# A change to a kernel

A Trainium2 kernel in raw Bass. Each change is traced through the code before it is run; then its result is given, and at the end why.

## The inputs

From the reference program:

~~~python
D_MODEL = 1024
BATCH = 1
SEQ = 256
DEPTH = 1
CHUNK = 64
HGRN_HEADS = 4
HGRN_DK = 128
HGRN_DV = 128
HGRN_WIDTH = HGRN_HEADS * HGRN_DK
HGRN_VWIDTH = HGRN_HEADS * HGRN_DV
HGRN_BLOCK = 16
HGRN_F_MIN = 1e-30
MLA_HEADS = 4
MLA_Q_RANK = 256
MLA_KV_RANK = 128
MLA_NOPE = 128
MLA_ROPE = 64
MLA_V = 128
MLA_QK = MLA_NOPE + MLA_ROPE
ROPE_THETA = 10000.0
Q_BLOCK = 128
MASK_VALUE = -1e30
S5_GROUPS = 32
S5_GROUP_CH = 16
S5_STATE = 64
S5_WIDTH = S5_GROUPS * S5_GROUP_CH
S5_DT_MIN = 0.001
S5_DT_MAX = 0.1
LRU_WIDTH = 512
LRU_BLOCKS = 8
LRU_BLOCK_W = LRU_WIDTH // LRU_BLOCKS
LRU_CONV = 4
LRU_C = 8.0
N_BRANCH = 4
BRANCH_WIDTH = 512
N_EXPERTS = 32
TOP_K = 4
EXPERT_FF = 1024
SWIGLU_ALPHA = 1.702
SWIGLU_LIMIT = 7.0
EXPERT_BLOCK = 256
DEEPNORM_ALPHA = (2.0 * DEPTH) ** 0.25
DEEPNORM_BETA = (8.0 * DEPTH) ** -0.25
LN_EPS = 1e-5
RMS_EPS = 1e-6
D_IN = sum(IN_SPLITS)
IN_OFFSETS = tuple(int(v) for v in np.cumsum(IN_SPLITS)[:-1])
~~~

The reference program's inputs, by name, type and shape:

~~~text
x: float32 [1, 256, 1024]
positions: int32 [1, 256]
w_in: float32 [1, 1024, 8128]
b_gate: float32 [1, 4, 1024]
hgrn_lb_logits: float32 [1, 512]
hgrn_norm_w: float32 [1, 512]
mla_q_norm_w: float32 [1, 256]
mla_wq_b: float32 [1, 256, 768]
mla_kv_norm_w: float32 [1, 128]
mla_wkv_b: float32 [1, 128, 1024]
s5_a_re: float32 [1, 32, 64]
s5_a_im: float32 [1, 32, 64]
s5_log_dt: float32 [1, 32]
s5_b_re: float32 [1, 32, 64, 16]
s5_b_im: float32 [1, 32, 64, 16]
s5_c_re: float32 [1, 32, 16, 64]
s5_c_im: float32 [1, 32, 16, 64]
s5_d: float32 [1, 32, 16]
s5_w_glu: float32 [1, 512, 512]
s5_b_glu: float32 [1, 512]
lru_conv_w: float32 [1, 4, 512]
lru_conv_b: float32 [1, 512]
lru_wa: float32 [1, 8, 64, 64]
lru_ba: float32 [1, 512]
lru_wx: float32 [1, 8, 64, 64]
lru_bx: float32 [1, 512]
lru_a_param: float32 [1, 512]
w_branch: float32 [1, 4, 512, 1024]
w_out: float32 [1, 1024, 1024]
ln1_w: float32 [1, 1024]
ln1_b: float32 [1, 1024]
ln2_w: float32 [1, 1024]
ln2_b: float32 [1, 1024]
router_w: float32 [1, 1024, 32]
router_b: float32 [1, 32]
moe_w1: float32 [1, 32, 1024, 2048]
moe_b1: float32 [1, 32, 2048]
moe_w2: float32 [1, 32, 1024, 1024]
moe_b2: float32 [1, 32, 1024]
~~~

## The kernel

This version passes the check below. Parts that the changes do not touch are left out, as marked.

~~~python
from contextlib import ExitStack
import numpy as np
import concourse.bass as bass
from concourse import mybir
ALU = mybir.AluOpType
ACT = mybir.ActivationFunctionType
F32 = mybir.dt.float32
I32 = mybir.dt.int32
U8 = mybir.dt.uint8
U32 = mybir.dt.uint32
X = mybir.AxisListType.X
P = 128
SEQ = 256
D = 1024
KD = D // P
TH = SEQ // P
HEADS = 4
# ... lines 18 to 27 left out
NE = 32
TOPK = 4
FF = 1024
CAP = 64
# ... lines 32 to 35 left out
LIMIT, SWA = 7.0, 1.702
# ... lines 37 to 46 left out
SLOT = 2048
R1 = 8
NU = 6
NW1 = 4
UNIT = 2 * SLOT
DOUBLE = 2 * UNIT
NDBL = 5
ROUND = 5
# ... lines 55 to 72 left out
STREAM = weight_stream()
PROJ = [c for c in STREAM if c[0] in COL]
NPAIR = NE // 2
# ... lines 76 to 79 left out
COMB_BANK = (6, 7, 2, 3)
LOGIT_BANK = (4, 4)
RANK_BANK = (6, 5)
def encoder_layer(nc, A, out, dbg=None):
    with ExitStack() as ctx:
        def sb(name, shape, dt=F32):
            return ctx.enter_context(nc.sbuf_tensor(name, shape, dt))
        def sem(name):
            return ctx.enter_context(nc.semaphore(name))
        banks = ctx.enter_context(nc.psum_tensor("banks", [P, 8, 512], F32))
        bank = [banks[:, i, :] for i in range(8)]
# ... lines 91 to 94 left out
        ident = sb("ident", [P, P])
# ... lines 96 to 104 left out
        iota = sb("iota", [P, SEQ])
# ... lines 106 to 200 left out
        g1, g2, g3 = m(512), m(512), m(512)
        ln_w, ln_b = at(m.o, D), at(m.o + D, D)
        actT = m(4, P)
        y_pair = m(D)
        wselT = m(2, P)
        wsel = m(2, P)
        sel = m(2, 2 * CAP)
        esel = m(CAP)
        logits = m(2, NE)
        wfull, rank = m(2, NE + 1), m(2, NE + 1)
        member = m(2, NE)
        top = m(2, 8)
        b2_all = m(D)
        cmp = at(cmp_at, NITEM, 96)
        wTd = m(2, P)
        rb = m(NE)
        rw = m(KD, NE)
        item_off = m(NITEM)
        item_ef = m(NITEM)
        cand = m(3, 96)
        counts = logits[:, 0, :]
# ... lines 222 to 230 stand in the diff
            s_psum smax_ready sexp_ready p_norm pT_psum pT_ready o_psum o_evac lbe_req lbe_ready lv_ready lv_psum lv_used mask_in hs_clear cross_ready
            ho_psum ho_sq hss_psum yA_ready merge_psum merge_used acc_ready xres_in ln_in sum_ready x_hat_ready cols_in rw_summed rw_const_psum rw_const_ready member_ready counts_ready nmr_ready
            hT_psum hT_act rw_in logit_psum rs_req rs_ready rb_in b_in topexp_req topexp_ready route_ready rank_psum wT_psum wT_ready esel_ready sel_ready sel_first mix_psum xg_first xg_psum xg_part expert_chunk_used gmin_ready sig_ready act_ready at_psum at_ready ypair_vec ypair_act
            wsel_ready wselT_psum wselT_ready comb_psum comb_used ln2_in out_ready out_sent v_chain f_chain a_chain g_chain items_ready spilled reloaded
            """.split()
        S = {n: sem(n) for n in names}
        def v_(name, i=0, n=1):
            return vec[:, VR[name] + i:VR[name] + i + n]
        turn = R1 // 2 - (len(STREAM) - 4)
        slot_of = {c: (i + turn) % R1 for i, c in enumerate(STREAM)}
        assert [slot_of[("wo", i)] for i in range(4)] == [4, 5, 6, 7]
        pieces = 2
        first_in = [sem(f"first_in{i}") for i in range(pieces)]
# ... lines 244 to 276 left out
        def double_source(e, d):
            if d < 2:
                return w1[e, 512 * d:512 * d + 512, :].rearrange("(p k) n -> p (k n)", k=4)
            return w2[e]
        def unit_source(e, c):
            return double_source(e, c // 2)[:, UNIT * (c % 2):UNIT * (c % 2) + UNIT]
        def place(d):
            return (d + NDBL - 1) % NDBL * DOUBLE
        def unit_at(m):
# ... lines 286 to 291 stand in the diff
            def load(e, c):
                sp.dma_start(unit_at(e * NU + c), unit_source(e, c)).then_inc(unit_landed[c], 16)
            def load_half(m):
                sp.dma_start(unit_at(m), unit_source(m // NU, m % NU)).then_inc(double_landed[m // 2 - NU // 2], 16)
            x_rows = A["xT"].rearrange("p (k t) -> p k t", k=KD)
            shape, src = chunk_source(STREAM[0])
            first = slot(slot_of[STREAM[0]], *shape)
            for i in range(pieces):
                ks = slice(KD // pieces * i, KD // pieces * (i + 1))
                sp.dma_start(xT[:, ks, :], x_rows[:, ks, :]).then_inc(first_in[i], 16)
                sp.dma_start(first[:, ks, :], src[:, ks, :]).then_inc(first_in[i], 16)
            for i, c in enumerate(STREAM):
                if i == 0:
                    continue
                if c == ("wo", 0):
                    sp.wait_ge(S["cross_ready"], 1)
                    load(0, 0)
                if i >= R1:
                    sp.wait_ge(S["chunk_used"], i - R1 + 1)
                shape, src = chunk_source(c)
                sp.dma_start(slot(slot_of[c], *shape), src).then_inc(landed[i % R1], 16)
            sp.wait_ge(S["yA_ready"], 2)
            load(0, 1)
            sp.wait_ge(S["chunk_used"], used_up("wb", 1, 1))
            load(0, 2)
            sp.wait_ge(S["chunk_used"], used_up("wb", 0, 1))
            load(0, 3)
            sp.wait_ge(S["acc_ready"], 4)
# ... lines 320 to 322 left out
            sp.wait_ge(S["chunk_used"], used_up("wo", 1))
            load_half(7)
            sp.wait_ge(S["chunk_used"], used_up("wo", 3))
            load_half(8)
            load_half(9)
            for m in range(2 * NDBL, 3 * NU):
                sp.wait_ge(S["expert_chunk_used"], m - 2 * NDBL + 1)
                load_half(m)
            def load_double(p, k):
                sp.wait_ge(S["expert_chunk_used"], p * (2 * NU) + (3 * NU + 2 * k - 2 * NDBL + 2))
                sp.dma_start(store[:, bass.ds(place(p * NU + (3 * NU // 2 + k)), DOUBLE)], double_source(p * 2 + (3 + k // 3), k % 3)).then_inc(double_landed[k], 16)
            with sp.Fori(0, NPAIR - 3) as p:
                for k in range(NU):
# ... lines 336 to 347 stand in the diff
            sp.wait_ge(S["items_ready"], 1)
            n_items = sp.value_load(item_e[0:1, NITEM:NITEM + 1], min_val=0, max_val=NITEM)
            with sp.If(n_items > 0):
                with sp.Fori(0, n_items) as j:
                    e = sp.value_load(item_e[0:1, bass.ds(j, 1)], min_val=0, max_val=NE - 1)
                    for c in range(NU):
                        sp.wait_ge(S["expert_chunk_used"], j * NU + NE * NU)
                        sp.dma_start(unit_at(LAST + c), unit_source(e, c)).then_inc(unit_landed[c], 16)
            sp.wait_ge(S["out_ready"], 1)
            sp.dma_start(out[0][0:P, :], y_acc[:, 0, :]).then_inc(S["out_sent"], 16)
            for dh in range(2):
                sp.wait_ge(S["out_ready"], 2 + dh)
                sp.dma_start(out[0][P:2 * P, 512 * dh:512 * dh + 512], y_acc[:, 1, 512 * dh:512 * dh + 512]).then_inc(S["out_sent"], 16)
            sp.wait_ge(S["out_sent"], 48)
        @block.gpsimd
        def _(pool):
# ... lines 364 to 370 left out
            link(nc.gpsimd.affine_select(out=ident[:, :], in_=ident[:, :], compare_op=ALU.not_equal, fill=1.0,
                                         base=0, pattern=[[-1, P]], channel_multiplier=1))
# ... lines 373 to 375 left out
            nc.gpsimd.iota(iota_i[:, :], pattern=[[1, SEQ]], base=0, channel_multiplier=0).then_inc(S["iota_ready"], 1)
            link(nc.gpsimd.memset(blockmask[:, :], 1.0))
            link(nc.gpsimd.affine_select(out=blockmask[:, :], in_=blockmask[:, :], compare_op=ALU.is_ge, fill=0.0,
                                         base=0, pattern=[[-16, 8]], channel_multiplier=1))
            link(nc.gpsimd.affine_select(out=blockmask[:, :], in_=blockmask[:, :], compare_op=ALU.is_ge, fill=0.0,
                                         base=15, pattern=[[16, 8]], channel_multiplier=-1))
            link(nc.gpsimd.memset(headmask[:, :], 1.0))
            link(nc.gpsimd.affine_select(out=headmask[:, :], in_=headmask[:, :], compare_op=ALU.is_ge, fill=0.0,
                                         base=0, pattern=[[-32, HEADS]], channel_multiplier=1))
            link(nc.gpsimd.affine_select(out=headmask[:, :], in_=headmask[:, :], compare_op=ALU.is_ge, fill=0.0,
                                         base=31, pattern=[[32, HEADS]], channel_multiplier=-1))
            link(nc.gpsimd.memset(earlier[:, :], 1.0))
            nc.gpsimd.affine_select(out=earlier[:, :], in_=earlier[:, :], compare_op=ALU.is_gt, fill=0.0,
                                    base=0, pattern=[[1, P]], channel_multiplier=-1).then_inc(S["const_ready"], 1)
# ... lines 390 to 394 left out
        def _(act):
# ... lines 396 to 403 left out
            for tile_, src in ((wa, "lru_wa"), (wx, "lru_wx")):
                act.dma_start(tile_[:, :, :].rearrange("p a b -> p (a b)"), A[src]).then_inc(S["lru_in"], 16)
# ... lines 406 to 409 left out
            def projected(c):
# ... lines 411 to 413 left out
                act.wait_ge(S["chunk_used"], STREAM.index(c) + 1)
                return bank[i % 2]
            def evac_gate(n):
                b = projected(("gl", n))
                for j in range(2):
                    ins = nc.scalar.activation(merge_gate[:, 2 * n + j, :], b[:, j * SEQ:(j + 1) * SEQ], ACT.Sigmoid,
                                               bias=v_("bgate", 2 * n + j))
# ... lines 421 to 429 left out
            nc.scalar.activation(small[:, 364:368], small[:, 360:364], ACT.Exp, scale=-1.0).then_inc(S["expa_ready"], 1)
# ... lines 431 to 438 left out
            for i in range(2):
                b = projected(("su", i))
                nc.scalar.activation(su[:, 2 * i:2 * i + 2, :].rearrange("p a b -> p (a b)"), b[:, :], ACT.Copy).then_inc(S["proj_evac"], 1)
            for i in range(4):
                act.wait_ge(S["gate_psum"], i + 1)
                nc.scalar.activation(lr_r[:, i, :], bank[3 + i][:, 0:SEQ], ACT.Sigmoid, bias=v_("ba", i)).then_inc(S["gate_act"], 1)
                nc.scalar.activation(lr_i[:, i, :], bank[3 + i][:, SEQ:], ACT.Sigmoid, bias=v_("bx", i)).then_inc(S["gate_act"], 1)
            act.wait_ge(S["sp_ready"], 1)
            act.wait_ge(S["gate_act"], 8)
            for i in range(4):
                nc.scalar.activation(lr_t[:, i, :], lr_r[:, i, :], ACT.Tanh, scale=small[:, 380 + i:381 + i]).then_inc(S["lru_exp"], 1)
                nc.scalar.activation(lx[:, i, 0:SEQ], lr_r[:, i, :], ACT.Exp, scale=small[:, 384 + i:385 + i]).then_inc(S["lru_exp"], 1)
            act.wait_ge(S["lru_exp"], 8)
            for i in range(4):
                nc.scalar.activation(lr_r[:, i, :], lr_r[:, i, :], ACT.Exp, scale=small[:, 376 + i:377 + i]).then_inc(S["lru_exp"], 1)
# ... lines 454 to 457 left out
            nc.scalar.activation(cq_s.rearrange("p a b -> p (a b)"), b[:, :], ACT.Copy).then_inc(S["proj_evac"], 1)
            for i in range(4):
                act.wait_ge(S["prep_psum"], i + 1)
                dst = (bT[:, 0], bT[:, 1], cT[:, 0], cT[:, 1])[i]
                nc.scalar.activation(dst.rearrange("p a b -> p (a b)"), bank[3 + i][:, :], ACT.Copy, scale=-1.0 if i == 3 else 1.0)\
                    .then_inc(S["prep_evac"], 1)
            def trig(q):
                act.wait_ge(S["f_ready"], q + 1)
                s, c = sinT[q % 2].rearrange("p a b -> p (a b)"), cosT[q % 2].rearrange("p a b -> p (a b)")
                nc.scalar.activation(s, s, ACT.Sin, scale=TWO_PI_LOW).then_inc(S["trig_ready"], 1)
                nc.scalar.activation(c, c, ACT.Sin, scale=-TWO_PI_LOW, bias=half_pi[:, 0:1]).then_inc(S["trig_ready"], 1)
# ... lines 469 to 480 left out
            def evac_decay(i):
                b = projected(("hf", i))
                nc.scalar.activation(hg_f[:, 512 * i:512 * i + 512], b[:, :], ACT.Sigmoid)
                nc.scalar.activation(hg_k[:, 512 * i:512 * i + 512], b[:, :], ACT.Sigmoid, scale=-1.0).then_inc(S["proj_evac"], 1)
# ... lines 485 to 489 left out
            nc.scalar.activation(ckv, b[:, 0:SEQ], ACT.Copy).then_inc(S["proj_evac"], 1)
            evac_decay(0)
            root(rst.rearrange("p a b -> p (a b)"), 1)
            for i in range(4):
                if i == 0:
                    act.wait_ge(S["glu_psum"], 1)
                if i == 2:
                    act.wait_ge(S["chunk_used"], STREAM.index(("wglu", 0)) + 1)
# ... lines 498 to 502 left out
            for n in range(6):
                if n < 5:
                    act.wait_ge(S["mla_psum"], n + 1)
                else:
                    act.wait_ge(S["chunk_used"], STREAM.index(("wkv", 0)) + 1)
                dst = (qn[:, 0:2], qn[:, 2:4], kn[:, 0:2], kn[:, 2:4], vv[:, 0], vv[:, 1])[n]
                if n < 4:
                    dst = dst.rearrange("p a b -> p (a b)")
                nc.scalar.activation(dst, bank[(6, 7, 5, 6, 7, 5)[n]][:, :], ACT.Copy).then_inc(S["mla_evac"], 1)
# ... lines 512 to 516 left out
            for n in range(8 + 2):
# ... lines 518 to 524 left out
                if n >= 1 and n - 1 < 8:
# ... lines 526 to 528 left out
                    nc.scalar.activation(probsT[i % 2][:, 0:nk, :].rearrange("p a b -> p (a b)"), bank[5][:, 0:nk * P], ACT.Copy).then_inc(S["pT_ready"], 1)
                if n >= 2 and n % 2 == 1:
                    h = (n - 3) // 2
                    act.wait_ge(S["o_psum"], h + 1)
                    nc.scalar.activation(yT[:, 1, h, :], bank[7][:, 0:SEQ], ACT.Copy).then_inc(S["o_evac"], 1)
# ... lines 534 to 558 left out
            act.dma_start(b2_all[0:NE, :], A["moe_b2"]).then_inc(S["b_in"], 16)
            def x_hat(half):
                for k in range(4):
                    ins = nc.scalar.activation(rows_apart(h_tok[:, half, :], k), every_second(x_res[:, half, :], k), ACT.Identity,
                                               scale=norm1[:, half, 14:15], bias=norm1[:, half, 15:16])
                ins.then_inc(S["x_hat_ready"], 1)
            def turned(r):
# ... lines 566 to 579 left out
            def gathered(g, first=False):
                act.wait_ge(S["xg_first"], g + 1)
                for k in range(KD):
                    if k == 4:
                        act.wait_ge(S["xg_psum"], g + 1)
                    src = first_place(k) if first else bank[2 + k // 4][:, (k % 4) * P:(k % 4 + 1) * P]
                    ins = nc.scalar.activation(xg[:, k, :], src, ACT.Identity,
                                               scale=ln1_cols[:, 2 * KD + k:2 * KD + k + 1], bias=ln1_cols[:, 3 * KD + k:3 * KD + k + 1])
                    if k % 2:
                        ins.then_inc(S["xg_part"], 1)
            def weights(m_):
                act.wait_ge(S["wselT_psum"], m_ + 1)
                nc.scalar.activation(wselT.rearrange("p a b -> p (a b)"), bank[7][:, 0:256], ACT.Copy).then_inc(S["wselT_ready"], 1)
            def expert(n, u, weights_of=None, gather_next=None):
                act.wait_ge(S["gmin_ready"], n + 1)
                nc.scalar.activation(g3, g1, ACT.Sigmoid, scale=SWA).then_inc(S["sig_ready"], 1)
                if weights_of is not None:
                    weights(weights_of)
                act.wait_ge(S["at_psum"], n + 1)
                nc.scalar.activation(actT.rearrange("p a b -> p (a b)"), bank[5][:, :], ACT.Copy).then_inc(S["at_ready"], 1)
                if gather_next is not None:
                    gathered(gather_next)
                act.wait_ge(S["expert_chunk_used"], n * NU + NU)
                nc.scalar.activation(y_pair[64 * u:64 * u + 64, 0:512], bank[4][0:64, :], ACT.Copy).then_inc(S["ypair_act"], 1)
            gathered(0, first=True)
            act.wait_ge(S["topexp_req"], 1)
            for half in range(2):
                nc.scalar.activation(wfull[:, half, 0:NE], logits[:, half, :], ACT.Exp, bias=small[:, 232 + half:233 + half]).then_inc(S["topexp_ready"], 1)
            act.wait_ge(S["wT_psum"], 1)
# ... lines 609 to 619 stand in the diff
                with act.Fori(0, n_items) as j:
                    gathered(j + NPAIR)
                    expert(j + NE, 0, j + NPAIR)
            for half in range(2):
                root(small[:, 314:315], 6 + half)
        @block.tensor
        def _(pe):
            mm = nc.tensor.matmul
            st = [0]
            pj = [0]
            def chunk(c):
                i = st[0]
                assert STREAM[i] == c, (STREAM[i], c)
                st[0] += 1
                pe.wait_ge(landed[i % R1], need[c])
# ... lines 635 to 705 left out
            for i in range(4):
                for q in range(4):
                    src = b_exp[:, i, 4 * q:4 * q + 4, :].rearrange("p a b -> p (a b)") if i < 2 else c_exp[:, i - 2, q, :]
# ... lines 709 to 754 left out
            pe.wait_ge(S["proj_evac"], PROJ.index(("ckv", 0)) + 1)
# ... lines 756 to 831 left out
            for n in range(1, 8):
                level(n - 1)
                scores(n)
                c, part = filler[n]
# ... lines 836 to 899 left out
            def bias(n):
                pe.wait_ge(S["esel_ready"], n + 1)
                for i in range(2):
                    for ct in range(2):
                        r = NE * (2 * i + ct)
                        mm(bank[i][64 * ct:64 * ct + 64, :], esel[r:r + NE, :], b1_all[r:r + NE, :], start=True, stop=False, tile_position=(r, 64 * ct))
# ... lines 906 to 942 left out
            last.then_inc(S["xg_psum"], 1)
            def gather(g, ks, cols=2 * CAP):
                if ks[0] == 0:
                    pe.wait_ge(S["sel_ready"], g + 1)
                for k in ks:
                    for half in range(2):
                        last = mm(bank[2 + k // 4][:, (k % 4) * P:(k % 4) * P + cols], h_tok[:, half, k * P:k * P + P], sel[:, half, 0:cols],
                                  start=half == 0, stop=half == 1)
                    if k == 3:
                        last.then_inc(S["xg_first"], 1)
                    elif k == KD - 1:
                        last.then_inc(S["xg_psum"], 1)
            def add_sum(i):
                half, dh = i // 2, i % 2
                return mm(bank[COMB_BANK[i]][:, :], ident[:, :], y_acc[:, half, 512 * dh:512 * dh + 512], start=True, stop=False)
            def first_unit(c):
                pe.wait_ge(unit_landed[c], 16)
# ... lines 960 to 972 stand in the diff
                def unit(c):
                    k = 3 * u + c // 2
                    if c % 2 == 0:
                        pe.wait_ge(double_landed[k], p * 16 + 32)
                    return unit_at(2 * (r * NU + NU // 2 + k) + c % 2)
                return unit
            def first_layer(unit, u, g, last_expert=False, first=False, gather_of=None, combine_of=None):
                col = u * CAP
                for c in range(NW1):
                    pe.wait_ge(S["xg_part"], g * NW1 + c + 1)
# ... lines 983 to 989 stand in the diff
                        gather(gather_of, (2 * c - 4, 2 * c - 3))
                    if combine_of is not None and c >= 2:
                        combine(combine_of, combine_of * 2 + 2, P, (c - 2,))
                    w = unit(c).rearrange("p (k n) -> p k n", k=2)
                    if c < NW1 - 1:
                        for kk in range(2):
                            for i in range(2):
                                for ct in range(2):
                                    last = mm(bank[i][64 * ct:64 * ct + 64, :], xg[:, 2 * c + kk, col:col + CAP],
                                              w[:, kk, i * FF + ct * 512:i * FF + ct * 512 + 512], start=False, stop=False)
                    else:
                        for i in range(2):
                            for kk in range(2):
                                for ct in range(2):
                                    last = mm(bank[i][64 * ct:64 * ct + 64, :], xg[:, 2 * c + kk, col:col + CAP],
                                              w[:, kk, i * FF + ct * 512:i * FF + ct * 512 + 512], start=False, stop=kk == 1)
# ... lines 1006 to 1024 stand in the diff
                    fh = c - NW1
                    for j in range(4):
                        for dh in range(2):
                            last = mm(bank[4][64 * dh:64 * dh + 64, :], actT[:, j, 64 * fh:64 * fh + 64], w[:, j, 512 * dh:512 * dh + 512],
                                      start=(fh, j) == (0, 0), stop=(fh, j) == (1, 3))
                    last.then_inc(S["expert_chunk_used"], 1)
            def weights(m_, rows_=P):
                if rows_ == P:
                    pe.wait_ge(S["comb_used"], m_ * 4 + 4)
                    pe.wait_ge(S["wsel_ready"], m_ + 1)
# ... lines 1035 to 1041 stand in the diff
                    pe.wait_ge(S["ypair_vec"], n)
                    pe.wait_ge(S["comb_used"], m_ * 4 + 4)
# ... lines 1044 to 1050 stand in the diff
                last.then_inc(S["rank_psum"], 1)
                pe.wait_ge(S["route_ready"], 1)
                for half in range(2):
                    last = nc.tensor.transpose(bank[7][0:NE, half * P:half * P + P], wfull[:, half, 0:NE], ident[:, :])
                last.then_inc(S["wT_psum"], 1)
            def second_bias():
                pe.wait_ge(S["wT_ready"], 1)
                pe.wait_ge(S["counts_ready"], 1)
                for i in range(4):
                    half, dh = i // 2, i % 2
                    mm(bank[COMB_BANK[i]][:, :], wTd[0:NE, half, :], b2_all[0:NE, 512 * dh:512 * dh + 512], start=True, stop=True).then_inc(S["comb_psum"], 1)
# ... lines 1062 to 1086 stand in the diff
                pe.wait_ge(S["spilled"], 1)
                with pe.Fori(0, n_items) as j:
                    bias(j + NE)
                    pe.wait_ge(S["comb_used"], j * 4 + (NPAIR + 1) * 4)
                    gather(j + NPAIR, range(KD), CAP)
                    weights(j + NPAIR, CAP)
                    first_layer(item_unit(j), 0, j + NPAIR)
                    second_layer(item_unit(j), j + NE)
                    combine(j + NPAIR, j + NE + 1, CAP, range(4))
                pe.wait_ge(S["comb_used"], n_items * 4 + (NPAIR + 1) * 4)
                for i in range(4):
                    half, dh = i // 2, i % 2
                    ins = mm(bank[COMB_BANK[i]][:, :], ident[:, :], y_acc[:, half, 512 * dh:512 * dh + 512], start=True, stop=True)
                ins.then_inc(S["reloaded"], 1)
        @block.vector
        def _(dve):
            V = nc.vector
            vc = [0]
            base = [0]
            tail = [False]
            fc = [0]
            def link(ins):
# ... lines 1109 to 1115 left out
                dve.wait_ge(S["v_chain"], base[0] + vc[0])
            def inverse_root(dst, src, eps, nth):
                link(V.tensor_scalar(dst, src, eps, None, ALU.add))
                V.reciprocal(dst, dst).then_inc(S["rs_req"], 1)
# ... lines 1120 to 1123 left out
            V.tensor_copy(iota[:, :], iota_i[:, :]).then_inc(S["iota_read"], 1)
# ... lines 1125 to 1294 left out
            dve.wait_ge(S["proj_evac"], PROJ.index(("ckv", 0)) + 1)
# ... lines 1296 to 1311 left out
            def decays(i):
                dve.wait_ge(S["proj_evac"], PROJ.index(("hf", i)) + 1)
# ... lines 1314 to 1322 left out
            dve.wait_ge(S["chunk_used"], STREAM.index(("wq", 0)) + 1)
# ... lines 1324 to 1353 left out
            def merge(br, j):
# ... lines 1355 to 1358 left out
                else:
                    dve.wait_ge(S["chunk_used"], STREAM.index(("wb", br, j // 2)) + 1)
                gate = merge_gate[:, 8 * br + 2 * j:8 * br + 2 * j + 2, :].rearrange(flat)
                dst = acc[:, 2 * j:2 * j + 2, :].rearrange(flat)
                V.tensor_tensor(dst if u < 4 else m_tmp, bank[3 + u % 2][:, :], gate, ALU.mult).then_inc(S["merge_used"], 1)
# ... lines 1364 to 1373 left out
            def scale(l):
# ... lines 1375 to 1395 left out
            dve.wait_ge(S["proj_evac"], PROJ.index(("hq", 1)) + 1)
# ... lines 1397 to 1434 left out
            V.tensor_scalar(esel, ones[:, 0:CAP], expert_mask[:, 0:1], None, ALU.mult).then_inc(S["esel_ready"], 1)
            def residual(half, dh):
                x = x_res[:, half, 512 * dh:512 * dh + 512]
                V.scalar_tensor_tensor(x, x, ALPHA, bank[MIX_BANK[half][dh]][:, :], ALU.mult, ALU.add).then_inc(S["sum_ready"], 1)
                dve.wait_ge(S["sum_ready"], 2 * half + dh + 1)
# ... lines 1440 to 1467 left out
            parts = hT[:, 0, :].rearrange("p (k e) -> p k e", e=NE)
# ... lines 1469 to 1486 left out
            dve.wait_ge(S["chunk_used"], len(STREAM))
# ... lines 1488 to 1505 left out
            V.memset(wfull[:, :, NE:NE + 1], 0.0).then_inc(S["route_ready"], 1)
# ... lines 1507 to 1511 left out
            def bias_row(e):
                V.tensor_scalar(esel, ones[:, 0:CAP], expert_mask[:, bass.ds(e, 1)], None, ALU.mult).then_inc(S["esel_ready"], 1)
            def select(p):
                for half in range(2):
                    for u in range(2):
                        ins = V.tensor_scalar(sel[:, half, u * CAP:(u + 1) * CAP], iota[:, 1:CAP + 1], rank[:, half, bass.ds(p * 2 + u, 1)], None, ALU.is_equal)
                ins.then_inc(S["sel_ready"], 1)
            def weigh(p):
                for half in range(2):
                    for u in range(2):
                        ins = V.tensor_scalar(wsel[:, half, u * CAP:(u + 1) * CAP], iota[:, 1:CAP + 1], rank[:, half, bass.ds(p * 2 + u, 1)],
                                              wfull[:, half, bass.ds(p * 2 + u, 1)], ALU.is_equal, ALU.mult)
                ins.then_inc(S["wsel_ready"], 1)
            def select_item(e, off):
                bias_row(e)
                for half in range(2):
# ... lines 1528 to 1540 stand in the diff
                if esel_next is not None:
                    bias_row(esel_next)
            def second_out(n, u):
                dve.wait_ge(S["expert_chunk_used"], n * NU + NU)
                V.tensor_copy(y_pair[64 * u:64 * u + 64, 512:1024], bank[4][64:128, :]).then_inc(S["ypair_vec"], 1)
            def combine(m_, first=False):
                for i in range(4):
                    half, dh = i // 2, i % 2
                    dst = y_acc[:, half, 512 * dh:512 * dh + 512]
                    dve.wait_ge(S["comb_psum"], m_ * 4 + i + 1)
                    if first:
                        ins = V.scalar_tensor_tensor(dst, dst, ALPHA, bank[COMB_BANK[i]][:, :], ALU.mult, ALU.add)
                    else:
                        ins = V.tensor_tensor(dst, dst, bank[COMB_BANK[i]][:, :], ALU.add)
                    ins.then_inc(S["comb_used"], 1)
# ... lines 1556 to 1558 left out
            dve.wait_ge(S["at_psum"], 1)
# ... lines 1560 to 1566 left out
            for dst, expert_code in ((item_ef, True), (item_off, False)):
                for b in range(3):
                    link(V.tensor_scalar(code[:, :, b:b + 1], iota[:, 0:NE].unsqueeze(2), 1.0 if expert_code else 0.0,
                                         0.0 if expert_code else float(CAP * (b + 1)), ALU.mult, ALU.add))
                link(V.tensor_scalar(small[:, 340:356], iota[:, 0:NITEM], 1.0, None, ALU.add))
                link(V.tensor_tensor(cmp, cand[:, 1, :].unsqueeze(1).to_broadcast([P, NITEM, 96]),
                                     small[:, 340:356].unsqueeze(2).to_broadcast([P, NITEM, 96]), ALU.is_equal))
                link(V.tensor_tensor(cmp, cmp, cand[:, 2, :].unsqueeze(1).to_broadcast([P, NITEM, 96]), ALU.mult))
                link(V.tensor_reduce(dst, cmp, X, ALU.add))
            link(V.tensor_copy(item_e[0:1, 0:NITEM], item_ef[0:1, :]))
            V.tensor_copy(item_e[0:1, NITEM:NITEM + 1], small[0:1, 507:508]).then_inc(S["items_ready"], 1)
# ... lines 1578 to 1584 stand in the diff
                swiglu(p * 2 + 1, 1, p * 2 + 2)
                second_out(p * 2 + 1, 1)
                swiglu(p * 2 + 2, 0, p * 2 + 3)
                dve.wait_ge(S["comb_used"], p * 4 + 4)
                combine(p + 1)
                dve.wait_ge(S["wselT_psum"], p + 1)
# ... lines 1591 to 1599 stand in the diff
            with dve.If(n_items > 0):
                for i in range(4):
                    half, dh = i // 2, i % 2
                    dve.wait_ge(S["comb_psum"], NPAIR * 4 + i + 1)
                    V.tensor_copy(y_acc[:, half, 512 * dh:512 * dh + 512], bank[COMB_BANK[i]][:, :]).then_inc(S["comb_used"], 1)
# ... lines 1605 to 1611 stand in the diff
                    second_out(j + NE, 0)
                    dve.wait_ge(S["comb_used"], j * 4 + (NPAIR + 1) * 4)
                    combine(j + NPAIR + 1)
                    dve.wait_ge(S["comb_used"], j * 4 + (NPAIR + 2) * 4)
                dve.wait_ge(S["reloaded"], 1)
            assert vc[0] - before == 4, vc[0] - before
            dve.wait_ge(S["ln2_in"], 32)
            tail[0] = True
            for half in range(2):
                st_ = small[:, 300:312].rearrange("p (a b) -> p a b", a=2)
                total = banks[:, COMB_BANK[2 * half]:COMB_BANK[2 * half] + 2, :]
                y = y_acc[:, half, :].rearrange("p (a b) -> p a b", a=2)
                for dh in range(2):
                    dve.wait_ge(S["comb_psum"], NPAIR * 4 + 2 * half + dh + 1)
# ... lines 1626 to 1697 left out
~~~

## The check

Each version is built for the chip and then run in the instruction-level simulator with its race detector on. The run must end, and the outputs must be finite and agree with the reference within bounds. A version can fail by a data race, a semaphore race, a deadlock, NaN or inf, wrong values, a read of memory that it has not written, or a refusal by the build. The simulator fills memory that was never written with NaN and refuses most reads of bytes that still belong to an earlier tile.

## Change 1, to the kernel above

~~~diff
--- before.py
+++ after.py
@@ -222,9 +222,14 @@
         top_i = sb("top_i", [P, 2, 8], U32)
         item_e = sb("item_e", [1, 32], I32)
         x_res = y_acc
+        y_last = [y_pair[:, 512 * i:512 * i + 512] for i in range(2)]
+        wsel_last = [wsel, sel]
+        wselT_last = [wselT, wTd]
+        actT_last = b2_all[:, 0:512].rearrange("p (a b) -> p a b", a=4)
         landed = [sem(f"landed{i}") for i in range(R1)]
         unit_landed = [sem(f"unit_landed{i}") for i in range(NU)]
         double_landed = [sem(f"double_landed{i}") for i in range(NU)]
+        late_landed = [sem(f"late_landed{i}") for i in range(8)]
         names = """chunk_used const_ready iota_ready iota_read vec_in s5_in lru_in pos_in ones_ready s5_small s5_mag s5_theta s5_trig0 exp_ready prep_psum prep_evac f_ready trig_ready bu_psum bu_free x_ready x_used
             y_evac gelu_ready glu_psum glu_gate gate_sum yC_ready proj_evac xc_ready gate_psum gate_act absa_ready expa_ready sp_ready
             lru_exp lru_b2 lru_sqrt yD_ready cos_req cos_ready sq_ready ss_psum norm_ready mla_psum mla_evac mla_masked
@@ -286,6 +291,12 @@
             lo = place(m // 2) + UNIT * (m % 2)
             return store[:, lo:lo + UNIT]
         LAST = (NE - 1) * NU
+        TAIL = [(NE - 2, c) for c in range(NW1)] + [(NE - 1, c) for c in range(NW1)]
+        TAIL += [(e, c) for e in (NE - 2, NE - 1) for c in range(NW1, NU)]
+        def tail_at(e, c):
+            return unit_at(LAST - NU + TAIL.index((e, c)))
+        def late(e, c, j):
+            return 4 * (e - NE + 2) + 2 * (c - NW1) + j
         ln2_w, ln2_b = unit_at(LAST - 4)[:, 0:D], unit_at(LAST - 4)[:, D:2 * D]
         @block.sync
         def _(sp):
@@ -336,12 +347,14 @@
                     load_double(p, k)
             for k in range(NU // 2):
                 load_double(NPAIR - 3, k)
-            for c in range(NU):
-                sp.wait_ge(S["expert_chunk_used"], LAST - NU + c - 2 * NDBL + 1)
-                load(NE - 2, c)
-            for c in range(NU):
-                sp.wait_ge(S["expert_chunk_used"], LAST + c - 2 * NDBL + 1)
-                sp.dma_start(unit_at(LAST + c), unit_source(NE - 1, c)).then_inc(double_landed[c], 16)
+            for i, (e, c) in enumerate(TAIL):
+                sp.wait_ge(S["expert_chunk_used"], LAST - NU + i - 2 * NDBL + 1)
+                if c < NW1:
+                    sp.dma_start(tail_at(e, c), unit_source(e, c)).then_inc(unit_landed[c] if e == NE - 2 else double_landed[c], 16)
+                else:
+                    for j in range(2):
+                        part = slice(SLOT * j, SLOT * j + SLOT)
+                        sp.dma_start(tail_at(e, c)[:, part], unit_source(e, c)[:, part]).then_inc(late_landed[late(e, c, j)], 16)
             sp.wait_ge(S["expert_chunk_used"], LAST - 3)
             sp.dma_start(ln2_w, A["ln2_w"].to_broadcast([P, D])).then_inc(S["ln2_in"], 16)
             sp.dma_start(ln2_b, A["ln2_b"].to_broadcast([P, D])).then_inc(S["ln2_in"], 16)
@@ -609,11 +622,28 @@
             nc.scalar.activation(wTd[0:NE].rearrange("p a b -> p (a b)"), bank[7][0:NE, 0:2 * P], ACT.Copy).then_inc(S["wT_ready"], 1)
             nc.scalar.activation(small[:, 505:506], half_pi[:, 0:1], ACT.Sigmoid)
             expert(0, 0)
-            with act.Fori(0, NPAIR - 1) as p:
+            with act.Fori(0, NPAIR - 2) as p:
                 expert(p * 2 + 1, 1, p, p + 1)
                 expert(p * 2 + 2, 0)
-            weights(NPAIR - 1)
-            expert(NE - 1, 1)
+            expert(NE - 3, 1, NPAIR - 2, NPAIR - 1)
+            def sigmoid(n):
+                act.wait_ge(S["gmin_ready"], n + 1)
+                nc.scalar.activation(g3, g1, ACT.Sigmoid, scale=SWA).then_inc(S["sig_ready"], 1)
+            def turned_act(n, dst):
+                act.wait_ge(S["at_psum"], n + 1)
+                nc.scalar.activation(dst.rearrange("p a b -> p (a b)"), bank[5][:, :], ACT.Copy).then_inc(S["at_ready"], 1)
+            def second_out(i, src):
+                act.wait_ge(S["expert_chunk_used"], LAST + 4 + 2 * i)
+                nc.scalar.activation(y_last[i][:, 0:256], src[:, 0:256], ACT.Copy).then_inc(S["ypair_act"], 1)
+            sigmoid(NE - 2)
+            turned_act(NE - 2, actT)
+            act.wait_ge(S["wselT_psum"], NPAIR)
+            nc.scalar.activation(wselT_last[0].rearrange("p a b -> p (a b)"), bank[7][:, 0:256], ACT.Copy)
+            nc.scalar.activation(wselT_last[1].rearrange("p a b -> p (a b)"), bank[7][:, 256:512], ACT.Copy).then_inc(S["wselT_ready"], 1)
+            sigmoid(NE - 1)
+            turned_act(NE - 1, actT_last)
+            second_out(0, bank[4])
+            second_out(1, bank[0])
             act.wait_ge(S["items_ready"], 1)
             n_items = act.value_load(item_e[0:1, NITEM:NITEM + 1], min_val=0, max_val=NITEM)
             with act.If(n_items > 0):
@@ -960,13 +990,13 @@
                 return unit_at(c)
             def last_but_one_unit(c):
                 pe.wait_ge(unit_landed[c], 32)
-                return unit_at(LAST - NU + c)
+                return tail_at(NE - 2, c)
             def last_unit(c):
                 pe.wait_ge(double_landed[c], (NPAIR + 1) * 16 if c < NU // 2 else NPAIR * 16)
-                return unit_at(LAST + c)
+                return tail_at(NE - 1, c)
             def item_unit(j):
                 def unit(c):
-                    pe.wait_ge(unit_landed[c], j * 16 + 48)
+                    pe.wait_ge(unit_landed[c], j * 16 + (48 if c < NW1 else 32))
                     return unit_at(LAST + c)
                 return unit
             def pair_unit(p, r, u):
@@ -983,7 +1013,14 @@
                     if first and c == NW1 - 1:
                         counts_and_weights()
                     if last_expert and c == 1:
-                        weights(NPAIR - 1)
+                        last_weights()
+                    if last_expert and c == 2:
+                        add_sum(2)
+                        add_sum(0)
+                    if last_expert and c == 3:
+                        pe.wait_ge(S["wselT_ready"], NPAIR)
+                        add_sum(3)
+                        add_sum(1)
                     if gather_of is not None and c >= 2:
                         if c == 2:
                             pe.wait_ge(S["comb_used"], gather_of * 4)
@@ -1006,19 +1043,15 @@
                             if i == 0:
                                 last.then_inc(S["gate_sum"], 1)
                     last.then_inc(S["expert_chunk_used"], 1)
-            def second_layer(unit, n, bias_next=None, last_expert=False):
-                if last_expert:
-                    add_sum(2)
-                    add_sum(0)
+            def turn_act(n):
                 pe.wait_ge(S["act_ready"], n + 1)
                 for j in range(4):
                     last = nc.tensor.transpose(bank[5][:, j * P:j * P + P], g1[:, j * P:j * P + P], ident[:, :])
                 last.then_inc(S["at_psum"], 1)
+            def second_layer(unit, n, bias_next=None):
+                turn_act(n)
                 if bias_next is not None:
                     bias(bias_next)
-                if last_expert:
-                    pe.wait_ge(S["wselT_ready"], NPAIR)
-                    add_sum(3)
                 pe.wait_ge(S["at_ready"], n + 1)
                 for c in range(NW1, NU):
                     w = unit(c).rearrange("p (k n) -> p k n", k=4)
@@ -1035,7 +1068,34 @@
                 for half in range(2):
                     last = nc.tensor.transpose(bank[7][0:rows_, half * P:half * P + P], wsel[:, half, 0:rows_], ident[:, :])
                 last.then_inc(S["wselT_psum"], 1)
-            def combine(m_, n, rows_, parts, on_sum=False):
+            def second_half_unit(i, c, j, turned, b):
+                pe.wait_ge(late_landed[late(NE - 2 + i, c, j)], 16)
+                w = tail_at(NE - 2 + i, c).rearrange("p (k n) -> p k n", k=4)
+                fh = c - NW1
+                for k in (2 * j, 2 * j + 1):
+                    for dh in range(2):
+                        last = mm(b[64 * dh:64 * dh + 64, :], turned[:, k, 64 * fh:64 * fh + 64], w[:, k, 512 * dh:512 * dh + 512],
+                                  start=(fh, k) == (0, 0), stop=(fh, k) == (1, 3))
+                if j:
+                    last.then_inc(S["expert_chunk_used"], 1)
+            def last_weights():
+                pe.wait_ge(S["comb_used"], NPAIR * 4)
+                pe.wait_ge(S["wsel_ready"], NPAIR)
+                for i in range(2):
+                    for half in range(2):
+                        last = nc.tensor.transpose(bank[7][:, (2 * i + half) * P:(2 * i + half + 1) * P], wsel_last[i][:, half, :], ident[:, :])
+                last.then_inc(S["wselT_psum"], 1)
+            def last_combine(i):
+                pe.wait_ge(S["ypair_act"], NE - 1 + i)
+                pe.wait_ge(S["ypair_vec"], NE - 1 + i)
+                for half in range(2):
+                    for dh in range(2):
+                        r = 64 * dh
+                        last = mm(bank[COMB_BANK[2 * half + dh]][:, :], wselT_last[i][r:r + 64, half, :], y_last[i][r:r + 64, :],
+                                  start=False, stop=i == 1, tile_position=(r, 0))
+                        if i == 1:
+                            last.then_inc(S["comb_psum"], 1)
+            def combine(m_, n, rows_, parts):
                 if parts[0] == 0:
                     pe.wait_ge(S["wselT_ready"], m_ + 1)
                     pe.wait_ge(S["ypair_act"], n)
@@ -1044,7 +1104,7 @@
                 for i in parts:
                     half, dh = i // 2, i % 2
                     mm(bank[COMB_BANK[i]][:, :], wselT[0:rows_, half, :], y_pair[0:rows_, 512 * dh:512 * dh + 512],
-                       start=not on_sum, stop=True).then_inc(S["comb_psum"], 1)
+                       start=True, stop=True).then_inc(S["comb_psum"], 1)
             def counts_and_weights():
                 for half in range(2):
                     last = mm(bank[6][:, 0:NE], ones[:, :], member[:, half, :], start=half == 0, stop=half == 1)
@@ -1062,25 +1122,37 @@
             first_layer(first_unit, 0, 0, first=True)
             second_bias()
             second_layer(first_unit, 0, 1)
-            def pair(p, r, second_unit):
+            def pair(p, r, second_unit, final=False):
                 first_layer(pair_unit(p, r, 0), 1, p, gather_of=p + 1)
                 weights(p)
                 gather(p + 1, range(4, KD))
                 second_layer(pair_unit(p, r, 0), p * 2 + 1, p * 2 + 2)
                 first_layer(second_unit, 0, p + 1, combine_of=p)
                 combine(p, p * 2 + 2, P, (2, 3))
-                second_layer(second_unit, p * 2 + 2, p * 2 + 3)
+                if not final:
+                    second_layer(second_unit, p * 2 + 2, p * 2 + 3)
             with pe.Fori(0, (NPAIR - 1) // ROUND - 1) as q:
                 for r in range(ROUND):
                     p = q * ROUND + r
                     pair(p, r, pair_unit(p, r, 1))
             for r in range(ROUND):
                 p = NPAIR - 1 - ROUND + r
-                pair(p, r, pair_unit(p, r, 1) if r < ROUND - 1 else last_but_one_unit)
+                pair(p, r, pair_unit(p, r, 1) if r < ROUND - 1 else last_but_one_unit, final=r == ROUND - 1)
+            turn_act(NE - 2)
+            bias(NE - 1)
             first_layer(last_unit, 1, NPAIR - 1, last_expert=True)
-            second_layer(last_unit, NE - 1, last_expert=True)
-            add_sum(1)
-            combine(NPAIR - 1, NE, P, range(4), on_sum=True)
+            pe.wait_ge(S["at_ready"], NE - 1)
+            for c, j in ((NW1, 0), (NW1, 1), (NW1 + 1, 0)):
+                second_half_unit(0, c, j, actT, bank[4])
+            turn_act(NE - 1)
+            second_half_unit(0, NW1 + 1, 1, actT, bank[4])
+            pe.wait_ge(S["at_ready"], NE)
+            second_half_unit(1, NW1, 0, actT_last, bank[0])
+            second_half_unit(1, NW1, 1, actT_last, bank[0])
+            last_combine(0)
+            second_half_unit(1, NW1 + 1, 0, actT_last, bank[0])
+            second_half_unit(1, NW1 + 1, 1, actT_last, bank[0])
+            last_combine(1)
             pe.wait_ge(S["items_ready"], 1)
             n_items = pe.value_load(item_e[0:1, NITEM:NITEM + 1], min_val=0, max_val=NITEM)
             with pe.If(n_items > 0):
@@ -1528,13 +1600,13 @@
                     link(V.tensor_scalar(sel[:, half, 0:CAP], iota[:, 1:CAP + 1], off, rank[:, half, bass.ds(e, 1)], ALU.add, ALU.is_equal))
                     ins = V.tensor_scalar(wsel[:, half, 0:CAP], sel[:, half, 0:CAP], wfull[:, half, bass.ds(e, 1)], None, ALU.mult)
                 ins.then_inc(S["sel_ready"], 1)
-            def swiglu(n, u, esel_next=None):
+            def swiglu(n, u, esel_next=None, last_expert=False):
                 dve.wait_ge(S["gate_sum"], n + 1)
                 V.tensor_scalar(g1, bank[0][:, :], LIMIT, None, ALU.min).then_inc(S["gmin_ready"], 1)
                 dve.wait_ge(S["gmin_ready"], n + 1)
                 dve.wait_ge(S["sig_ready"], n + 1)
                 link(V.tensor_tensor(g3, g3, g1, ALU.mult))
-                dve.wait_ge(S["expert_chunk_used"], n * NU + NW1)
+                dve.wait_ge(S["expert_chunk_used"], LAST + 2 if last_expert else n * NU + NW1)
                 link(V.tensor_scalar(g2, bank[1][:, :], LIMIT, -LIMIT, ALU.min, ALU.max))
                 V.scalar_tensor_tensor(g1.rearrange("p (j q) -> p q j", j=4), g2.rearrange("p (q j) -> p q j", j=4), 1.0, g3.rearrange("p (q j) -> p q j", j=4), ALU.add, ALU.mult)\
                     .then_inc(S["act_ready"], 1)
@@ -1578,7 +1650,7 @@
             second_out(0, 0)
             dve.wait_ge(S["items_ready"], 1)
             before = vc[0]
-            with dve.Fori(0, NPAIR - 1) as p:
+            with dve.Fori(0, NPAIR - 2) as p:
                 base[0] = p * 4
                 dve.wait_ge(S["xg_psum"], p + 1)
                 select(p + 1)
@@ -1591,9 +1663,26 @@
                 weigh(p + 1)
                 second_out(p * 2 + 2, 0)
             assert vc[0] - before == 4, vc[0] - before
-            base[0] = (NPAIR - 2) * 4
-            swiglu(NE - 1, 1)
-            second_out(NE - 1, 1)
+            base[0] = (NPAIR - 3) * 4
+            dve.wait_ge(S["xg_psum"], NPAIR - 1)
+            select(NPAIR - 1)
+            swiglu(NE - 3, 1, NE - 2)
+            second_out(NE - 3, 1)
+            swiglu(NE - 2, 0, NE - 1)
+            dve.wait_ge(S["comb_used"], (NPAIR - 1) * 4)
+            combine(NPAIR - 1)
+            dve.wait_ge(S["wselT_psum"], NPAIR - 1)
+            dve.wait_ge(S["xg_psum"], NPAIR)
+            for i in range(2):
+                for half in range(2):
+                    for u in range(2):
+                        ins = V.tensor_scalar(wsel_last[i][:, half, u * CAP:(u + 1) * CAP], iota[:, 1:CAP + 1], rank[:, half, NE - 2 + i:NE - 1 + i],
+                                              wfull[:, half, NE - 2 + i:NE - 1 + i], ALU.is_equal, ALU.mult)
+            ins.then_inc(S["wsel_ready"], 1)
+            swiglu(NE - 1, 1, last_expert=True)
+            for i in range(2):
+                dve.wait_ge(S["expert_chunk_used"], LAST + 4 + 2 * i)
+                V.tensor_copy(y_last[i][:, 256:512], bank[4 * (1 - i)][:, 256:512]).then_inc(S["ypair_vec"], 1)
             dve.wait_ge(S["comb_used"], NPAIR * 4)
             n_items = dve.value_load(item_e[0:1, NITEM:NITEM + 1], min_val=0, max_val=NITEM)
             before = vc[0]
@@ -1605,7 +1694,7 @@
                 dve.wait_ge(S["comb_used"], (NPAIR + 1) * 4)
                 V.memset(small[:, 509:510], 0.0).then_inc(S["spilled"], 1)
                 with dve.Fori(0, n_items) as j:
-                    base[0] = j * 4 + (NPAIR - 2) * 4
+                    base[0] = j * 4 + (NPAIR - 3) * 4
                     e = dve.value_load(item_e[0:1, bass.ds(j, 1)], min_val=0, max_val=NE - 1)
                     select_item(e, item_off[:, bass.ds(j, 1)])
                     swiglu(j + NE, 0)
~~~

### Trace

1. The hunks, in order.
 - Names: `y_last` (the two column halves of `y_pair`), `wsel_last = [wsel, sel]`, `wselT_last = [wselT, wTd]`, `actT_last` in `b2_all`, eight `late_landed` semaphores.
 - `TAIL`, `tail_at`, `late`: a new order for the last twelve units.
 - Sync: one loop over `TAIL` replaces two loops; semaphores `unit_landed`, `double_landed`, `late_landed`.
 - Scalar: the loop loses one trip; the last two experts are unrolled; each engine copies 256 columns of bank 4 and of bank 0.
 - Tensor: `last_unit`, `item_unit`, `first_layer`, `turn_act`, `second_half_unit`, `last_weights`, `last_combine`; banks 0, 4, 5, 7 and 6, 7, 2, 3.
 - Vector: the loop loses one trip, `base` values move, two weight tiles are built, `swiglu` gets a new wait.

2. Does the consumption order match `TAIL`? NE = 32, NU = 6, so LAST = 186. On the tensor queue the first layer of expert 30 brings `expert_chunk_used` from 180 to 184, that of expert 31 to 188, then (30,4), (30,5), (31,4), (31,5) give 189 to 192. The waits are 188 (`LAST + 2`), 190 and 192 (`LAST + 4 + 2 * i`). The order of `TAIL` is the same, so these counts agree.

3. Are slots reused safely? The ring holds ten units. Entry i goes to unit 180+i after `LAST - NU + i - 2 * NDBL + 1` = 171+i, so unit 170+i has been used. Entries 10 and 11 take the slots of (30,0) and (30,1) after 181 and 182. `ln2_w` takes unit 182 after 183, when (30,2) has been used. Item loads use units 186 to 191 after 192. No weight bytes are overwritten early.

4. Do the landing totals agree? `unit_landed[c]` holds 16 from expert 0 and, for c < 4, 32 after expert 30. For c = 4, 5 it stays 16, so the item wait `j*16 + 32` matches. `double_landed[0..2]` hold 32 + 14·16 = 256 before the tail, and [3] holds 240. After (31,c) they are 272 and 256, the values in `last_unit`. The totals are right.

5. Can a tail increment help meet an older wait on `double_landed`? The older waits for expert 29 come from `pair_unit` with p = 14, u = 0: `pe.wait_ge(double_landed[k], p * 16 + 32)`, that is 256, where k = c//2. They stand before units 174 (k = 0), 176 (k = 1) and 178 (k = 2).
 - The increments to reach 256 come from `load_double(NPAIR - 3, k)`, raising 240 to 256. The sync queue does not wait for these loads to land.
 - Entry i = 4, (31,0), waits for 175: unit 174 used, so the wait on [0] has passed.
 - Entry i = 5, (31,1), waits for 176: only unit 175 used. The wait on [1], before unit 176, need not have passed.
 - Entry i = 6, (31,2), waits for 177: only unit 176 used. The wait on [2] stands before unit 178.
 - Entry i = 7, (31,3), waits for 178; the last old wait on [3] was 240 for expert 28, long past.

6. Did the removed code have this? The old gate was `LAST + c - 2 * NDBL + 1` = 177+c: 178 for c = 1 and 179 for c = 2, past units 177 and 178. The old wait on [1] or [2] had been met in both cases. `load_double(p, k)` similarly waits for p·12+2k+10, after unit p·12+6+2k whose wait used the previous value. Moving expert 31's first four units two places earlier broke this for c = 1 and c = 2.

7. Does queue order close it? Both loads are issued by the sync engine on one queue. The Trainium skill's DMA page states that completion is not FIFO per issuing engine, that two DMAs in flight on one semaphore can let a wait pass early, and that each in-flight buffer needs its own semaphore. Thus 256 on `double_landed[1]` can be made from parts of expert 29's second double and of (31,1). No other wait orders them. This is a semaphore race, and the tensor engine could read stale weights.

8. The weight tiles. `sel` is overwritten after `xg_psum` 16, when the last gather has read it; `wsel` after `wselT_psum` 15. `wTd` and `b2_all` were last read by `second_bias`, earlier on the tensor queue than the increments that gate the new writes. These are ordered.

9. The banks of the sum. `add_sum(2)` and `add_sum(0)` write banks 2 and 6 at c = 2. `xg_part` 63 then covers k up to 5; `comb_used` 64 in `last_weights` covers banks 2 and 6 and `y_acc`. That count also shows all of bank 3 read, and at c = 3 `wselT_ready` 16 covers bank 7. The accumulating matmuls use `start=False` on bits set by `add_sum`.

10. Banks 0, 4, 5. `bias(NE - 1)` follows `act_ready` 31, so `swiglu(30)` has read banks 0 and 1. Bank 5 is rewritten after `at_ready` 31. Bank 0 receives expert 31's second layer after `at_ready` 32. `y_last` is written after 190, past `combine(14)`. `ypair_act` reaches 31 and 32, as `NE - 1 + i` asks.

11. Do the two copies collide? Scalar reads `src[:, 0:256]` while Vector reads `[:, 256:512]` of the same bank, on all 128 partitions, after the same wait and with nothing between them. Earlier they took partitions 0-63 and 64-127. The Trainium skill's PSUM page reports an error even for two reads in one bank and quadrant. Whether the detector counts two reads is not shown; this comes later than step 7 in any case.

12. Chains and deadlock. Two links per `swiglu`: after 14 trips the chain is 56 beyond `before`, and vc shows 4, so `base` = 52 = (NPAIR - 3)·4. Item trips add 4 each, consistently. The wait for `wsel_ready` 16 at c = 1 needs `swiglu(30)` and `xg_psum` 16, both already fed, so no cycle appears.

13. Weighed: the two under-gated entries, (31,1) and (31,2), leave increments unordered with waits for 256, independent of data, and are met at units 176 and 178. The shared-bank reads at 190 come second. The remaining places close. The forecast is a semaphore race on `double_landed[1]`, then [2].

Verdict before the run: it fails with a semaphore race (chance of passing: 17 in 100).

### Result

The version failed with a semaphore race.

~~~text
SemaphoreRace: PE (I-3826) waits for semaphore $115 double_landed1 >= 256, which can be met by SP (I-302) (incremented it to 256) and also by SP (I-316) (incremented it to 272): on hardware the wait may pass after either.
~~~

## Trying a fix

Step 5 found it. SP's I-302 is `load_double(NPAIR - 3, 1)`, reaching 256; I-316 is entry (31,1), reaching 272. PE's wait for 256 is expert 29's before unit 176. Entry (31,2) repeats the slip on `double_landed[2]`. Both need semaphores without a pending wait: `unit_landed[4]` and `unit_landed[5]`.

~~~diff
--- before.py
+++ after.py
@@ -231,4 +231,5 @@
         double_landed = [sem(f"double_landed{i}") for i in range(NU)]
         late_landed = [sem(f"late_landed{i}") for i in range(8)]
+        last_landed = [double_landed[0], unit_landed[4], unit_landed[5], double_landed[3]]
         names = """chunk_used const_ready iota_ready iota_read vec_in s5_in lru_in pos_in ones_ready s5_small s5_mag s5_theta s5_trig0 exp_ready prep_psum prep_evac f_ready trig_ready bu_psum bu_free x_ready x_used
             y_evac gelu_ready glu_psum glu_gate gate_sum yC_ready proj_evac xc_ready gate_psum gate_act absa_ready expa_ready sp_ready
@@ -351,5 +352,5 @@
                 sp.wait_ge(S["expert_chunk_used"], LAST - NU + i - 2 * NDBL + 1)
                 if c < NW1:
-                    sp.dma_start(tail_at(e, c), unit_source(e, c)).then_inc(unit_landed[c] if e == NE - 2 else double_landed[c], 16)
+                    sp.dma_start(tail_at(e, c), unit_source(e, c)).then_inc(unit_landed[c] if e == NE - 2 else last_landed[c], 16)
                 else:
                     for j in range(2):
@@ -993,9 +994,9 @@
                 return tail_at(NE - 2, c)
             def last_unit(c):
-                pe.wait_ge(double_landed[c], (NPAIR + 1) * 16 if c < NU // 2 else NPAIR * 16)
+                pe.wait_ge(last_landed[c], ((NPAIR + 1) * 16, 32, 32, NPAIR * 16)[c])
                 return tail_at(NE - 1, c)
             def item_unit(j):
                 def unit(c):
-                    pe.wait_ge(unit_landed[c], j * 16 + (48 if c < NW1 else 32))
+                    pe.wait_ge(unit_landed[c], j * 16 + 48)
                     return unit_at(LAST + c)
                 return unit
~~~

`unit_landed[4]` and `[5]` stand at 16 from expert 0, whose waits precede the gates 176 and 177. Entries (31,1) and (31,2) bring 32; item loads follow count 192, so the item wait is 48 for every c. Entries (31,0) and (31,3) keep semaphores whose older waits have passed. No semaphore is added. What remains is step 11: Scalar and Vector read one bank together, which the detector may refuse, or a fault in a left-out line. Chance of passing: 80 in 100.

The patched version failed with a data race.

~~~text
PsumBankConflict: PSUM bank conflict (core 0): Activation READ(banks) and the earlier DVE READ(banks) both use PSUM bank 4, partitions 0-31, and nothing orders them: the earlier instruction is DVE instruction #903 and engine Activation is only synchronized with DVE instructions through #902. Two engines may not access one 2048-byte PSUM bank within the same 32-partition quadrant at the same time, reads included and whether or not their bytes overlap (here partitions 0-127 on DVE and 0-127 on Activation): the bank is one single-ported RAM per partition and the hardware does not arbitrate. On trn2 the NEFF runs to completion and NRT reports TRAINIUM_NC_ERROR_TYPE_PSUM_COLLISION (NRT_EXEC_COMPLETED_WITH_ERR, code 1004), a colliding read can return corrupted data and a colliding Activation or DVE write is mostly dropped; measured for every pairing of a PE write, an Activation read or write and a DVE read or write in one block, clean across quadrants and across banks. Order the two with a semaphore wait, or put them on different banks. (neuron-cc's scheduler fences such pairs, in a pass c
~~~

### A second try, on top of the first

The first fault is gone: the message no longer concerns `double_landed`, and it shows the fault of step 11, which the semaphore race hid. After `expert_chunk_used` reaches 190, Scalar's `second_out(0, bank[4])` reads columns 0 to 255 and Vector's copy reads columns 256 to 511 of bank 4. Both cover partitions 0-127, so they meet in each quadrant; neither waits for the other. Separate columns do not help, as the message says. DVE #903 is likely Vector's copy. The copies out of bank 0, after 192, have the same slip. A repair must order the engines or separate them by quadrant. Giving Scalar partitions 0-63 and Vector 64-127, as in the earlier `second_out`, keeps them concurrent and needs no wait. The message is cut after "in a pass c".

~~~diff
--- before.py
+++ after.py
@@ -636,5 +636,5 @@
             def second_out(i, src):
                 act.wait_ge(S["expert_chunk_used"], LAST + 4 + 2 * i)
-                nc.scalar.activation(y_last[i][:, 0:256], src[:, 0:256], ACT.Copy).then_inc(S["ypair_act"], 1)
+                nc.scalar.activation(y_last[i][0:64, :], src[0:64, :], ACT.Copy).then_inc(S["ypair_act"], 1)
             sigmoid(NE - 2)
             turned_act(NE - 2, actT)
@@ -1684,5 +1684,5 @@
             for i in range(2):
                 dve.wait_ge(S["expert_chunk_used"], LAST + 4 + 2 * i)
-                V.tensor_copy(y_last[i][:, 256:512], bank[4 * (1 - i)][:, 256:512]).then_inc(S["ypair_vec"], 1)
+                V.tensor_copy(y_last[i][64:128, :], bank[4 * (1 - i)][64:128, :]).then_inc(S["ypair_vec"], 1)
             dve.wait_ge(S["comb_used"], NPAIR * 4)
             n_items = dve.value_load(item_e[0:1, NITEM:NITEM + 1], min_val=0, max_val=NITEM)
~~~

Scalar now touches quadrants 0 and 1 and Vector quadrants 2 and 3, in bank 4 and in bank 0, so no pair shares a bank and quadrant. Together they still fill all 128 rows and 512 columns of each `y_last`. The increments are unchanged, and `last_combine` waits for both engines before reading. The remaining risk is another bank conflict or a fault behind left-out lines; steps 9 and 10 order the other bank uses. Chance of passing: 86 in 100.

The patched version passed the check.

The runs confirm both cures: the semaphore race left after the first try, the bank conflict after the second; the patched version was not run on a chip. The mends for `double_landed[2]` and bank 0 were tested by no run alone. The first try's count of 16 on `unit_landed[4]` and `[5]` rests on loads in left-out lines; the printed wait for 16 in `first_unit` and the passing run agree with it. The patch gives up the change's column split of the last copies. The second try's "must order the engines or separate them by quadrant" is too narrow: the message also allows "different banks".

## Why change 1 failed

For a wait for at least a count, an increment it did not count is safe when ordered after the wait or after the counted increments; the older gates gave the first. The Trainium skill's PSUM page bars two engines from one bank and quadrant at once, reads included; the split at partition 64 kept that. Both faults are real on a chip: the early wait can let matmuls read stale weights, and by the message a colliding read can return corrupted data.

The trace in hindsight. Steps 5 and 6 decided the first failure, and their gates and totals hold on a recount.

Step 11 named the second fault and left open whether the detector counts two reads. The second run settles that: it does, and disjoint columns do not help. Step 11 was also right that this fault comes later than step 7: it showed only once the semaphore race was gone.

Step 12's claim of no cycle agrees with the patched version, which ended without a deadlock; the patch changes none of the waits that step names. Step 8's last reads of `wTd` and `b2_all` rest partly on left-out lines.

To carry over. When loads sharing a counting semaphore are issued earlier, compare each new issue gate with the place of the last older wait on that semaphore, unless the load already follows the increments which that wait counts. A right final total does not show that the older wait has passed. When two engines share a PSUM bank, split their work by quadrant, not by column, order them, or use different banks.
